# A change to a kernel

A Trainium2 kernel in raw Bass. Each change is traced through the code before it is run; then its result is given, and at the end why.

## The inputs

From the reference program:

~~~python
D_MODEL = 1024
BATCH = 1
SEQ = 1024
DEPTH = 1
CHUNK = 64
Q_BLOCK = 128
MEM_LEN = 256
NORM_EPS = 1e-6
MIX_WIDTH = D_MODEL
MLA_WIDTH = MIX_WIDTH // 2
RWKV_WIDTH = MIX_WIDTH - MLA_WIDTH
MLA_HEADS = 8
MLA_V_DIM = MLA_WIDTH // MLA_HEADS
MLA_NOPE_DIM = MLA_V_DIM
MLA_ROPE_DIM = MLA_NOPE_DIM // 2
MLA_Q_RANK = 3 * D_MODEL // 16
MLA_KV_RANK = D_MODEL // 8
ROPE_THETA = 10000.0
RWKV_HEAD = 64
RWKV_HEADS = RWKV_WIDTH // RWKV_HEAD
DECAY_RANK = 32
ICL_RANK = 32
GATE_RANK = 96
VRES_RANK = 32
GN_EPS = 64e-5
CA_HEADS = 4
CA_HEAD_DIM = D_MODEL // CA_HEADS
D_FF = 4 * D_MODEL
MLA_COLS = MLA_Q_RANK + MLA_KV_RANK + MLA_ROPE_DIM
RWKV_COLS0 = 3 * RWKV_WIDTH + DECAY_RANK + ICL_RANK + GATE_RANK
RWKV_COLS = RWKV_COLS0 + VRES_RANK
IN_COLS0 = MLA_COLS + RWKV_COLS0
IN_COLS = MLA_COLS + RWKV_COLS
kernel_name = "hybrid_mla_rwkv7_stream_encoder"
~~~

The reference program's inputs, by name, type and shape:

~~~text
x: float32 [1, 1024, 1024]
mem: float32 [1, 256, 1024]
positions: int32 [1, 1024]
mix_norm: float32 [1, 1024]
w_in_first: float32 [1024, 2048]
w_in_rest: float32 [0, 1024, 2080]
shift_mu_first: float32 [1696]
shift_mu_rest: float32 [0, 1728]
mla_q_norm: float32 [1, 192]
mla_w_uq: float32 [1, 192, 768]
mla_kv_norm: float32 [1, 128]
mla_w_ukv: float32 [1, 128, 1024]
mla_out_norm: float32 [1, 512]
rwkv_w0: float32 [1, 512]
rwkv_w2: float32 [1, 32, 512]
rwkv_a0: float32 [1, 512]
rwkv_a2: float32 [1, 32, 512]
rwkv_g2: float32 [1, 96, 512]
rwkv_v0: float32 [0, 512]
rwkv_v2: float32 [0, 32, 512]
rwkv_k_k: float32 [1, 512]
rwkv_k_a: float32 [1, 512]
rwkv_r_k: float32 [1, 8, 64]
rwkv_ln_w: float32 [1, 512]
rwkv_ln_b: float32 [1, 512]
w_out: float32 [1, 1024, 1024]
ca_norm: float32 [1, 1024]
mem_norm: float32 [1024]
ca_wq: float32 [1, 1024, 1024]
ca_wkv: float32 [1, 1024, 2048]
ca_wo: float32 [1, 1024, 1024]
mlp_norm: float32 [1, 1024]
mlp_w_up: float32 [1, 1024, 4096]
mlp_w_down: float32 [1, 4096, 1024]
final_norm: float32 [1024]
~~~

## The kernel

This version passes the check below. Parts that the changes do not touch are left out, as marked.

~~~python
from contextlib import ExitStack
import math
import numpy as np
import concourse.bass as bass
from concourse import mybir
F32 = mybir.dt.float32
F32R = mybir.dt.float32r
I32 = mybir.dt.int32
ACT = mybir.ActivationFunctionType
ALU = mybir.AluOpType
AX_X = mybir.AxisListType.X
P = 128
D = 1024
S = 1024
KT = D // P
NW = S // P
HALF = 512
MEM = 256
CH = 64
NC = S // CH
HD = 64
BLK = 16
LEVELS = 2
# ... lines 24 to 27 left out
PAIRS = 4
# ... lines 29 to 37 left out
T_CQ, T_CQWA, T_CKV, T_GK, T_R, T_K, T_V = 0, 1, 2, 3, 4, 8, 12
# ... lines 39 to 42 left out
C_ID, C_MS, C_ML, C_BQ, C_SEL, C_E1, C_E2, C_BO, C_BM, C_RA, C_RB = (
# ... lines 44 to 46 left out
NCON = 1942
SPARE = 1280
# ... lines 49 to 96 left out
SLOTS = 44
# ... lines 98 to 118 left out
        self.sem, self.names, self.n = semaphore, names, len(names)
# ... lines 120 to 124 left out
    def one(self, name):
        assert self.names[self.next % self.n] == name, (self.names[self.next % self.n], name)
        self.next += 1
        return 1
def build(nc, x_t, mem_t, pos, wall, vecs, con_d, headw, wv_d, lora_d, out_t):
    with ExitStack() as ctx:
# ... lines 131 to 143 left out
        proj, hid, sbx, memr = overlay(("proj", [P, 16, S], F32), ("hid", [P, KT, 2, S], F32R),
# ... lines 145 to 148 left out
        con = sb("con", [P, NCON + SPARE])
# ... lines 150 to 162 left out
        PS = ctx.enter_context(nc.psum_tensor("PS", [P, 8, HALF], F32))
        def two(b):
            return PS[:, b:b + 2, :].rearrange("p a n -> p (a n)")
        def win(w):
            return slice(P * w, P * w + P)
# ... lines 168 to 195 left out
        rAL = [hs_[:, t:t + S].rearrange("p (w h n) -> p w h n", w=NW, h=2) for t in (0, 3072)]
        rXX = [hs_[:, t:t + 2048].rearrange("p (a w h n) -> p a w h n", a=2, w=NW, h=2) for t in (1024, 5120)]
        rQ = [sc_w[:, P * n:P * n + P].rearrange("p (h n) -> p h n", h=2) for n in range(2)]
# ... lines 199 to 207 left out
        rST = tmp[:, :, :].rearrange("p a (c h n) -> p (a c) h n", h=2, n=HD)
# ... lines 209 to 215 left out
        def chunk(c):
            return slice(CH * c, CH * c + CH)
# ... lines 218 to 386 left out
        P_POOL = Steps(sem("prep_pool"), each(["rt", "kh", "bh"]))
        O_PE = Steps(sem("post_pe"), each(["vs0", "vs1", "lg0", "lg1"]))
        O_ACT = Steps(sem("post_act"), each(["ysq", "vl0", "vl1", "vf"]))
# ... lines 390 to 404 stand in the diff
                l_pe += [f"mn{v}" for v in ab]
                l_pool += [f"dg{v}" for v in ab]
                l_dve += [f"mt{p}_{g}"]
                for k in range(4):
                    c = 4 * g + k
                    if c < NC - 1:
                        l_dve += [f"st{p}_{c}"]
# ... lines 412 to 422 stand in the diff
                    l_pe += [f"akv{v}" for v in nx]
                    l_act += [f"akv{v}" for v in nx]
        L_PE, L_ACT, L_DVE, L_POOL = (Steps(sem("loop_pe"), l_pe), Steps(sem("loop_act"), l_act),
# ... lines 426 to 431 stand in the diff
                return ()
            if i < 9:
                return ((0,), (1,), (2,), (3, 4), (5, 6), (7, 8, 9), (10, 11), (12, 13, 14), (15, 16, 17))[i]
# ... lines 435 to 448 left out
        STEPS = (MP_ACT, MP_DVE, MP_PE, M_PE, M_ACT, M_DVE, M_POOL, P_PE, P_ACT, P_DVE, P_POOL, O_PE, O_ACT, O_DVE,
                 L_PE, L_ACT, L_DVE, L_POOL, C_PE, C_ACT, C_DVE, W_SUM, X_SUM, EV)
        block = ctx.enter_context(nc.Block())
        @block.sync
        def _(sp):
# ... lines 454 to 462 left out
            sp.dma_start(con[:, 0:NCON], con_d).then_inc(con_loaded, 16)
# ... lines 464 to 482 left out
            sp.dma_start(posi, pos.broadcast_to([P, S])).then_inc(pos_loaded, 16)
# ... lines 484 to 512 left out
            def inverse(n):
# ... lines 514 to 519 left out
                if n >= 2:
                    sp.wait_ge(L_PE.sem, L_PE.at(f"pg{n - 2}_{NW - 1}", -1))
# ... lines 522 to 542 left out
            sp.wait_ge(L_PE.sem, L_PE.at(f"tok2_{NW - 1}", -1))
# ... lines 544 to 548 left out
            def loop_read(name):
                sp.wait_ge(L_PE.sem, L_PE.at(name, -1))
# ... lines 551 to 619 left out
        def _(pool):
# ... lines 621 to 636 left out
            nc.gpsimd.memset(step[:, 0:S:CH], 0.0).then_inc(step_made, 1)
            split_weights(U_IN, 10)
            def pair_norm(p):
# ... lines 640 to 644 left out
                nc.gpsimd.tensor_tensor(mFac, mSq, con[:, C_NH:C_NH + 16], ALU.pow).then_inc(
                    M_POOL.sem, M_POOL.one(f"pw{p}"))
            def prep(n, s):
                i = n % 2
                wt = rW.rearrange("p (c t) -> p c t", c=NC)[:, :, CH - 1:CH].broadcast_to([P, NC, CH])
                if s == 17:
                    pool.wait_ge(P_ACT.sem, P_ACT.at(f"W_{n}", -1))
                    if n >= 2:
                        pool.wait_ge(L_PE.sem, L_PE.at(f"ry{n - 2}_{NW - 1}", -1))
# ... lines 654 to 665 left out
            def value_split(u):
                high, low = v_homes[u]
                pool.wait_ge(mv_loaded[u], 16)
                if u == 0:
                    pool.wait_ge(L_PE.sem, L_PE.at(f"tok2_{NW - 1}", -1))
                if u == 1:
                    pool.wait_ge(xn_ready, KT + 3)
                if u == 2:
                    pool.wait_ge(L_PE.sem, L_PE.at(f"tok3_{NW - 1}", -1))
# ... lines 675 to 684 left out
            for p in range(PAIRS):
# ... lines 686 to 688 left out
                if p == PAIRS - 2:
                    for s in range(SLOTS):
                        prep(0, s)
            for p in range(PAIRS):
                for g in range(NW // 2):
                    for k in range(2):
                        w, i = 2 * g + k, k
                        if w >= 2:
                            pool.wait_ge(L_DVE.sem, L_DVE.at(f"mt{p}_{w // 2 - 1}", -1))
                        elif p >= 1:
                            pool.wait_ge(L_DVE.sem, L_DVE.at(f"mt{p - 1}_{NW // 2 - 1}", -1))
                        if w == 0:
                            pool.wait_ge(P_ACT.sem, P_ACT.at(f"wt1_{p}", -1))
                            pool.wait_ge(rp_dve, RP_SET)
                        nc.gpsimd.tensor_tensor(
                            rDg[0:HD, 256 * i:256 * i + 256].rearrange("p (c h n) -> p c h n", c=2, h=2),
# ... lines 705 to 712 stand in the diff
            pool.wait_ge(L_PE.sem, L_PE.at(f"y{PAIRS - 1}_{NC - 1}", -1))
            split_weights(U_OUT, 10)
            for u in range(K_EARLY, KT):
# ... lines 716 to 725 left out
            for g in range(SLOT_END):
# ... lines 727 to 734 left out
                elif n and part == P1:
# ... lines 736 to 749 left out
        def _(pe):
# ... lines 751 to 849 left out
            def m_at(st, name):
                pe.wait_ge(st.sem, st.at(name, -1))
# ... lines 852 to 953 left out
            def r_at(st, name):
                pe.wait_ge(st.sem, st.at(name, -1))
# ... lines 956 to 959 left out
            def prep(n, s):
                i, wa, sem_ = n % 2, slice(64, P), P_PE.sem
                def one(name):
                    return P_PE.one(f"{name}_{n}")
# ... lines 964 to 1001 left out
                if s == BONUS:
                    r_at(P_DVE, f"rk_{n}")
                    block_sums(0, C_BO, proj[:, T_R + n, :], 7).then_inc(sem_, one("rk0"))
                if s == BONUS + 1:
                    r_at(P_DVE, f"bv0_{n}")
                    block_sums(1, C_BO, proj[:, T_R + n, :], 7).then_inc(sem_, one("rk1"))
            def post(m, s):
                y, sem_ = proj[:, T_R + m, :], O_PE.sem
                def one(name):
                    return O_PE.one(f"{name}_{m}")
# ... lines 1012 to 1019 left out
                if s == 16:
                    r_at(O_ACT, f"vl1_{m}")
                    pe.wait_ge(gate_loaded, 16 * (m + 1))
                    low_rank(lora_g[m % 2][0:96], slice(0, 96), T_GK, 6, 0).then_inc(sem_, one("lg0"))
                if s == 17:
                    if m < PAIRS - 1:
                        r_at(O_DVE, f"out0_{m}")
                    low_rank(lora_g[m % 2][0:96], slice(0, 96), T_GK, 6 if m < PAIRS - 1 else 0, 1).then_inc(sem_, one("lg1"))
            def scores(p, w):
# ... lines 1029 to 1033 left out
                if w % 2:
                    r_at(L_DVE, f"sc{p}_{w - 1}")
                elif w >= 2:
                    r_at(L_DVE, f"mt{p}_{w // 2 - 1}")
                elif p >= 1:
                    r_at(L_DVE, f"mt{p - 1}_{NW // 2 - 1}")
                for h, c in ((0, 0), (1, 1), (0, 1), (1, 0)):
                    rows = slice(HD * h, HD * h + HD)
                    nc.tensor.matmul(PS[chunk(c), h, 0:CH], rB[i][rows, win(w)][:, chunk(c)], rAR[i][rows, w, 1, chunk(c)],
                                     start=True, stop=True)
                    last = nc.tensor.matmul(PS[chunk(c), h, CH:3 * CH].rearrange("p (a n) -> p a n", a=2),
                                            proj[rows, T_K + p, win(w)][:, chunk(c)], rAR[i][rows, w, :, chunk(c)],
                                            start=True, stop=True)
                last.then_inc(L_PE.sem, L_PE.one(f"sc{p}_{w}"))
            def tokens(p, w):
# ... lines 1049 to 1051 left out
                r_at(L_DVE, f"sc{p}_{w + 1 - w % 2}")
                nc.tensor.transpose(PS[:, b, 0:P], rAR[i][:, w, 0, :], ident)
                nc.tensor.transpose(PS[:, b, P:2 * P], rBh[i][:, win(w)], ident)
                nc.tensor.transpose(PS[:, b, 2 * P:3 * P], rKh[i][:, win(w)], ident)
                nc.tensor.matmul(PS[:, b, 3 * P:4 * P], proj[:, T_V + p, win(w)], con[:, C_CV:C_CV + P],
                                 start=True, stop=True).then_inc(
                    L_PE.sem, L_PE.one(f"tok{p}_{w}"))
            def a_v(p, w):
                s = w % 2
                r_at(L_ACT, f"vz{p}_{w}")
                for h in range(2):
                    for c in range(2):
                        last = nc.tensor.matmul(PS[chunk(c), s, HD * h:HD * h + HD], rSC[s][chunk(c), h, 1, :],
                                                rVZ[s][chunk(c), h, HD:P], start=True, stop=True)
                last.then_inc(L_PE.sem, L_PE.one(f"akv{p}_{w}"))
            def double_q(lv, p, w):
# ... lines 1068 to 1077 stand in the diff
                    for c in range(2):
                        last = nc.tensor.matmul(PS[chunk(c), 2 + 2 * s, CH * h:CH * h + CH], rAL[p % 2][chunk(c), w, h, :],
                                                rXX[p % 2][chunk(c), 1, w, h, :], start=True, stop=True)
                last.then_inc(L_PE.sem, L_PE.one(f"q{lv}_{p}_{w}"))
# ... lines 1082 to 1100 stand in the diff
                s = w % 2
                r_at(L_ACT, f"akv{p}_{w}")
                r_at(L_DVE, f"z{LEVELS - 1}_{p}_{w}")
                for h in range(2):
                    for c in range(2):
                        last = nc.tensor.matmul(PS[chunk(c), 2 + 2 * s, win(h)], rXX[p % 2][chunk(c), 1, w, h, :],
                                                rAG[s][chunk(c), h, :], start=True, stop=True)
                last.then_inc(L_PE.sem, L_PE.one(f"pg{p}_{w}"))
# ... lines 1109 to 1114 stand in the diff
                    def to_y(c):
                        return PS[HD:P, 2 + 2 * s + c, CH * h:CH * h + CH]
                    def from_b(c, to, cols):
                        nc.tensor.matmul(to, rPG[s][chunk(c), h, cols], rSC[s][chunk(c), h, 0, :], start=True, stop=False)
                    def from_k(c):
                        nc.tensor.matmul(to_y(c), rVZ[s][chunk(c), h, HD:P], rSC[s][chunk(c), h, 2, :], start=False, stop=True)
                    from_b(0, to_r(0), slice(0, HD))
                    from_b(1, to_y(1), slice(HD, P))
                    from_b(1, to_r(1), slice(0, HD))
                    from_b(0, to_y(0), slice(HD, P))
                    from_k(0)
                    from_k(1)
                    for c in range(2):
                        last = nc.tensor.matmul(to_r(c), con[:, C_SEL + CH * h:C_SEL + CH * h + CH],
                                                rAR[p % 2][:, w, 1, chunk(c)], start=False, stop=True)
                last.then_inc(L_PE.sem, L_PE.one(f"ry{p}_{w}"))
            def carry(p, w):
                s = w % 2
                for h in range(2):
                    hc = slice(HD * h, HD * h + HD)
                    to = slice(P * s + HD * h, P * s + HD * h + HD)
                    def take(c, cols, left, k, start, stop):
                        return nc.tensor.matmul(PS[cols, c, to], left[chunk(c), h, cols], rBK[s][chunk(c), k, hc],
                                                start=start, stop=stop)
                    low, high = slice(0, HD), slice(HD, P)
# ... lines 1140 to 1145 left out
                last.then_inc(L_PE.sem, L_PE.one(f"mn{p}_{w}"))
            def state(p, c):
                s = c // 2 % 2
                r_at(L_DVE, f"mt{p}_{c // 4}")
                r_at(L_ACT, f"ry{p}_{c // 2}")
                if c >= 1:
# ... lines 1152 to 1172 stand in the diff
                    attention_end(s)
                if p < PAIRS - 1:
                    prep(p + 1, s)
                elif s == 9:
                    memory_sums()
            def memory_sums():
                r_at(P_DVE, f"bv1_{PAIRS - 1}")
                for kt in range(KT):
                    pe.wait_ge(mm_act, kt // 4 + 1)
                    last = nc.tensor.matmul(PS[:, 7, 0:MEM], con[:, C_ONE:C_ONE + 1].broadcast_to([P, P]),
# ... lines 1183 to 1185 left out
            def memory_values(u):
                high, low = v_homes[u % 3]
                if u < V_EARLY:
                    pe.wait_ge(mv_first_rest, u + 1)
                else:
                    pe.wait_ge(mv_rest, u - V_EARLY + 1)
# ... lines 1192 to 1198 stand in the diff
                        for half in range(2):
                            last = nc.tensor.matmul(PS[:, V_BANKS[t][half], :], memn(u, a)[:, win(t)], w[:, halves(half)],
                                                    start=(u == 0 and a == 0 and w is high), stop=(u == KT - 1 and a == 1))
                last.then_inc(mv_done, 1)
            def memory_keys(u):
# ... lines 1204 to 1210 left out
                for kt in range(KT):
                    for w, b in ((high, 0), (high, 1), (low, 0)):
                        last = nc.tensor.matmul(PS[:, 6 + u % 2, 0:MEM], w[:, win(kt)], memn(kt, b),
# ... lines 1214 to 1254 left out
                    if stage is scores and w or stage is tokens and not w:
                        keep_busy(2 + w, 2 * P)
                    stage(0, w)
# ... lines 1258 to 1274 stand in the diff
                        beside(p, t + 4 + k)
                    for k in range(4):
                        c = 4 * g + k
                        if k == 0:
                            outputs(p, c)
                        if c < NC - 1:
# ... lines 1281 to 1289 stand in the diff
            for u, s in enumerate((6, 7, 16, 17)):
                memory_values(u)
                post(PAIRS - 1, s)
# ... lines 1293 to 1308 left out
            def c_at(st, name):
                pe.wait_ge(st.sem, st.at(name, -1))
            def cscores(g):
# ... lines 1312 to 1316 left out
                for w in range(2):
                    for k in range(2):
                        last = nc.tensor.matmul(PS[:, 4 + g % 2, MEM * w:MEM * w + MEM], cQ[:, 2 * a + k, win(2 * j + w)],
# ... lines 1320 to 1418 left out
        def _(act):
# ... lines 1420 to 1424 left out
            def heads(n):
                for kt in range(KT):
                    act.wait_ge(scaled, KT * n + kt + 1)
                    nc.scalar.copy(xn[:, kt, 0, :], tmp[:, kt % 2, :]).then_inc(head_ready, 1)
# ... lines 1429 to 1446 left out
            nc.scalar.activation(mCos, mT[1], ACT.Sin, bias=con[:, C_PI2:C_PI2 + 1], scale=-1.0).then_inc(
                MP_ACT.sem, MP_ACT.one("cos"))
            act.wait_ge(acc_free, T_CQ + 3)
            nc.scalar.activation(mQ, proj[:, T_CQ, :], ACT.Square).then_inc(MP_ACT.sem, MP_ACT.one("sq1"))
            act.wait_ge(acc_free, T_CQWA + 3)
            nc.scalar.activation(mK[0:HD], proj[0:HD, T_CQWA, :], ACT.Square).then_inc(MP_ACT.sem, MP_ACT.one("sq2"))
            act.wait_ge(acc_free, T_CKV + 3)
            nc.scalar.activation(mP[0], proj[:, T_CKV, :], ACT.Square).then_inc(MP_ACT.sem, MP_ACT.one("sq3"))
            def latent_factor(bank, name, rows, dst):
                act.wait_ge(MP_PE.sem, MP_PE.at(f"s{name}", -1))
                nc.scalar.activation(dst, two(bank), ACT.Ln, bias=con[:, C_EPS:C_EPS + 1], scale=1.0 / rows).then_inc(
# ... lines 1458 to 1463 left out
            nc.scalar.activation(proj[64:96, T_CQWA, :], proj[64:96, T_CQWA, :], ACT.Tanh).then_inc(rp_act, 1)
            act.wait_ge(acc_free, T_GK + 3)
            nc.scalar.activation(proj[0:96, T_GK, :], proj[0:96, T_GK, :], ACT.Tanh, scale=0.5).then_inc(rp_act, 1)
            act.wait_ge(MP_DVE.sem, MP_DVE.at("kr", -1))
            act.wait_ge(MP_DVE.sem, MP_DVE.at("cq1", -1))
            nc.scalar.copy(cq_upper, proj[0:HD, T_CQWA, HALF:S]).then_inc(MP_ACT.sem, MP_ACT.one("cqu"))
            def m_at(st, name):
                act.wait_ge(st.sem, st.at(name, -1))
            def keys(h):
                m_at(M_PE, f"kp{h}")
                nc.scalar.copy(mK[0:HD, 0:HALF], PS[0:HD, 2, :])
                nc.scalar.copy(mK[0:HD, HALF:S], PS[HD:P, 3, :]).then_inc(M_ACT.sem, M_ACT.one(f"k{h}"))
            def values(p):
                m_at(M_PE, f"vp{p}")
                nc.scalar.copy(mV.rearrange("p w n -> p (w n)"), two(4)).then_inc(M_ACT.sem, M_ACT.one(f"v{p}"))
# ... lines 1479 to 1488 left out
            def turned(h, q):
# ... lines 1490 to 1494 left out
                nc.scalar.copy(mPT[q % 2][:, 0:P * (q + 1)], two(4)[:, 0:P * (q + 1)]).then_inc(
                    M_ACT.sem, M_ACT.one(f"t{h}_{q}"))
            def keep_other(h, j):
# ... lines 1498 to 1502 left out
                nc.scalar.copy(mO[h // 2 % 2][own, n * j:n * j + n], PS[other, 6, 0:n]).then_inc(
# ... lines 1504 to 1507 left out
            def r_at(st, name):
                act.wait_ge(st.sem, st.at(name, -1))
            def prep(n, s):
                i, sem_ = n % 2, P_ACT.sem
                def one(name):
                    return P_ACT.one(f"{name}_{n}")
# ... lines 1514 to 1523 left out
                if s == 5:
                    r_at(P_DVE, f"kk_{n}")
                    if n >= 2:
                        r_at(L_PE, f"tok{n - 2}_{NW - 1}")
                    nc.scalar.activation(rBh[i], rKK, ACT.Square).then_inc(sem_, one("kksq"))
                if s in (6, 7):
                    r_at(P_PE, f"ks{s - 6}_{n}")
                    if s == 6 and n >= 2:
                        r_at(L_PE, f"tok{n - 2}_{NW - 1}")
# ... lines 1533 to 1544 left out
                if s == 12:
                    if n >= 2:
                        r_at(L_POOL, f"dg{n - 2}_{NW - 1}")
                    wt = rW.rearrange("p (c t) -> p c t", c=NC)[:, :, CH - 1]
                    nc.scalar.copy(rWT[i][:, :, 0], wt[0:HD]).then_inc(sem_, one("wt0"))
                    nc.scalar.copy(rWT[i][:, :, 1], wt[HD:P]).then_inc(sem_, one("wt1"))
                if s == 17:
                    r_at(P_DVE, f"nkk_{n}")
                    if n >= 2:
                        r_at(L_PE, f"tok{n - 2}_{NW - 1}")
                    nc.scalar.copy(rAR[i][:, :, 0, :].rearrange("p w (c t) -> p w c t", c=2)[:, :, :, 0],
                                   rKK.rearrange("p (w c t) -> p w c t", w=NW, c=2)[:, :, :, 0]).then_inc(
# ... lines 1557 to 1563 stand in the diff
                if s in (6, 7):
                    r_at(O_PE, f"vs{s - 6}_{m}")
                    nc.scalar.activation(rSq[:, halves(s - 6)], PS[:, 6, :], ACT.Ln, bias=con[:, C_GE:C_GE + 1]).then_inc(
# ... lines 1567 to 1570 left out
            def tokens(p, w):
                s = w % 2
                tok = PS[:, s, :].rearrange("p (k h n) -> p k h n", k=4, h=2)
                r_at(L_PE, f"tok{p}_{w}")
                nc.scalar.copy(rAG[s][:, :, 0:HD], tok[:, 0]).then_inc(L_ACT.sem, L_ACT.one(f"ag{p}_{w}"))
                nc.scalar.copy(rBK[s].rearrange("p k (h n) -> p k h n", h=2), tok[:, 1:3]).then_inc(
                    L_ACT.sem, L_ACT.one(f"bk{p}_{w}"))
                nc.scalar.copy(rVZ[s][:, :, HD:P], tok[:, 3]).then_inc(L_ACT.sem, L_ACT.one(f"vz{p}_{w}"))
            def a_v(p, w):
                s = w % 2
                r_at(L_PE, f"akv{p}_{w}")
# ... lines 1582 to 1587 stand in the diff
                    prep(p + 1, s)
                else:
                    memory_step(s)
            def mixed_high(i):
# ... lines 1592 to 1602 left out
                nc.scalar.copy(xn[:, at, 0, :], mixed(kt)).then_inc(head_ready, 1)
            def memory_high(k):
                act.wait_ge(mm_dve, 2 * k + 2)
                r_at(O_DVE, f"yb_{1 if k < 3 else 2}")
                nc.scalar.copy(mem_tiles[k][:, :, 0, :], mem_raw[k // 2][:, HALF * (k % 2):HALF * (k % 2) + HALF].rearrange(
                    "p (k t) -> p k t", k=2)).then_inc(mn_head, 1)
            def memory_step(s):
# ... lines 1610 to 1614 left out
                if s == 10:
                    act.wait_ge(mm_pe, 1)
                    nc.scalar.activation(mem_rs, PS[:, 7, 0:MEM], ACT.Ln, bias=con[:, C_EPS:C_EPS + 1],
# ... lines 1618 to 1632 left out
            def value_high(u):
                act.wait_ge(mv_loaded[u], 16)
                act.wait_ge(mv_done, u - 2)
                nc.scalar.copy(v_homes[u % 3][0], v_raw[u]).then_inc(mv_head, 1)
            def value_out(k):
                t, half = k // 2, k % 2
                act.wait_ge(mv_done, KT)
                nc.scalar.copy(cV[:, t, halves(half)], PS[:, V_BANKS[t][half], :]).then_inc(mv_out, 1)
            def key_high(u):
# ... lines 1642 to 1644 left out
                nc.scalar.copy(k_homes[u][0], k_raw[u % 3]).then_inc(mk_head, 1)
            def key_out(u):
                act.wait_ge(mk_done, u + 1)
                nc.scalar.copy(cK[:, u, :], PS[:, 6 + u % 2, 0:MEM]).then_inc(mk_out, 1)
# ... lines 1649 to 1667 left out
                if h % 2 == 1 and h < MLA_HEADS - 1:
                    values(h // 2 + 1)
            for w in range(2):
# ... lines 1671 to 1682 stand in the diff
                            L_ACT.sem, L_ACT.one(f"pg{p}_{w}"))
                    beside(p, t + 4)
                    for w in ab:
                        r_at(L_PE, f"ry{p}_{w}")
                        nc.scalar.copy(rRY[w % 2].rearrange("p c h n -> p c (h n)"), PS[:, 2 + 2 * (w % 2):4 + 2 * (w % 2), 0:P]).then_inc(
                            L_ACT.sem, L_ACT.one(f"ry{p}_{w}"))
# ... lines 1689 to 1702 stand in the diff
            post(PAIRS - 1, 2)
            mixed_high(6)
            value_high(3)
# ... lines 1706 to 1726 left out
            for kt in range(KT):
                act.wait_ge(scaled, KT + kt + 1)
                nc.scalar.copy(xn[:, kt, 0, :], tmp[:, kt % 2, :]).then_inc(head_ready, 1)
                if 1 <= kt <= 4:
                    key_out(kt + 3)
            with act.Fori(0, 4) as i:
                for k in range(2):
                    act.wait_ge(acc_ready, 2 * i + (U_Q + k + 3))
                    nc.scalar.copy(cQ[:, bass.ds(2 * i + k, 1), :].rearrange("p a t -> p (a t)"),
# ... lines 1736 to 1754 left out
            def w_high(g):
# ... lines 1756 to 1774 left out
                nc.scalar.copy(w_split_of(g)[:, 0, :], w_source(g)).then_inc(mw_head, 1)
            def x_high(d):
# ... lines 1777 to 1788 left out
                nc.scalar.copy(x_split_of(d)[:, 0, :], x_source(d)).then_inc(mx_head, 1)
            def x_stage(d):
                act.wait_ge(mx_rest, d - 1) if d >= 2 else None
                nc.scalar.copy(PS[:, PS_BANKS + d % 2, :], x_source(d)).then_inc(mx_staged, 1)
            def keep(g):
                n, part, j = part_of(g)
                if part == P1:
# ... lines 1796 to 1804 left out
                    nc.scalar.copy(home, PS[:, g % PS_BANKS, :]).then_inc(part_kept, 1)
# ... lines 1806 to 1855 left out
        def _(dve):
# ... lines 1857 to 1897 left out
            nc.vector.tensor_copy(mask_row[:, 0:P], con[0:1, C_RA:C_RA + P]).then_inc(mask_made, 1)
            nc.vector.tensor_copy(mask_row[:, P:2 * P], con[0:1, C_RB:C_RB + P]).then_inc(mask_made, 1)
            def evict(u, first, n, src, ready, count, freed, parts):
# ... lines 1901 to 1907 left out
                nc.vector.scalar_tensor_tensor(proj[:, t, first + 1:first + 1 + m], src[:, 0:m], vec[:, V_MU + t:V_MU + t + 1],
                                               proj[:, t, first + 1:first + 1 + m], ALU.mult, ALU.add).then_inc(freed, 1)
# ... lines 1910 to 1962 left out
            nc.vector.tensor_scalar(proj[0:96, T_GK, :], proj[0:96, T_GK, :], 0.5, 0.5, ALU.mult, ALU.add).then_inc(
# ... lines 1964 to 1968 left out
            def m_at(st, name):
                dve.wait_ge(st.sem, st.at(name, -1))
# ... lines 1971 to 2002 left out
            def r_at(st, name):
                dve.wait_ge(st.sem, st.at(name, -1))
            def halves(k):
                return slice(HALF * k, HALF * k + HALF)
            def prep(n, s):
# ... lines 2008 to 2080 left out
                if s in SUBST:
                    for j in SUBST[s]:
# ... lines 2083 to 2089 left out
                        r(nc.vector.tensor_tensor(part, bA[:, j + 1:BLK, j:j + 1].broadcast_to(shape),
                                                  bX[:, j:j + 1, 0:j + 1].broadcast_to(shape), ALU.mult), f"xm{j}")
# ... lines 2092 to 2096 left out
            def post(m, s):
                y = proj[:, T_R + m, :]
# ... lines 2099 to 2116 left out
            def masked_scores(p, w):
                s = w % 2
                r_at(L_PE, f"sc{p}_{w}")
                nc.vector.tensor_tensor(rSC[s].rearrange("p h k n -> p h (k n)"), PS[:, 0:2, 0:3 * CH],
# ... lines 2121 to 2126 stand in the diff
                    attention_end(s)
                if p < PAIRS - 1:
                    prep(p + 1, s)
                else:
                    memory_step(s)
# ... lines 2132 to 2207 left out
            nc.vector.tensor_copy(rST[HD:P], ident[HD:P, HD:P].rearrange("p (a b n) -> p a b n", a=1, b=1)
                                  .broadcast_to([HD, NC, 2, HD])).then_inc(rp_dve, 1)
            nc.vector.memset(rST[0:HD, 0], 0.0).then_inc(rp_dve, 1)
# ... lines 2211 to 2237 stand in the diff
                    r_at(L_PE, f"mn{p}_{ab[1]}")
                    nc.vector.tensor_tensor(
                        rMT.rearrange("p (s c n) -> p c s n", s=2, c=2),
                        PS[:, 0:2, 0:256].rearrange("p c (s n) -> p c s n", s=2),
                        rDg.rearrange("p (s c n) -> p c s n", s=2, c=2), ALU.add).then_inc(
                        L_DVE.sem, L_DVE.one(f"mt{p}_{g}"))
                    beside(p, t + 6)
                    for k in range(4):
                        c = 4 * g + k
# ... lines 2247 to 2257 stand in the diff
            post(PAIRS - 1, 15)
            value_low(5)
            post(PAIRS - 1, 16)
# ... lines 2261 to 2283 left out
            def crow_max(g):
                cols = slice(2 * (g % 8), 2 * (g % 8) + 2)
# ... lines 2286 to 2526 left out
        for st in STEPS:
# ... lines 2528 to 2596 left out
~~~

## The check

Each version is built for the chip and then run in the instruction-level simulator with its race detector on. The run must end, and the outputs must be finite and agree with the reference within bounds. A version can fail by a data race, a semaphore race, a deadlock, NaN or inf, wrong values, a read of memory that it has not written, or a refusal by the build. The simulator fills memory that was never written with NaN and refuses most reads of bytes that still belong to an earlier tile.

## Change 1, to the kernel above

~~~diff
--- before.py
+++ after.py
@@ -390,15 +390,15 @@
         O_DVE = Steps(sem("post_dve"), each(["yn", "yb", "out0", "out1"]))
         l_pe, l_act, l_dve, l_pool = ["sc0_0", "sc0_1", "tok0_0", "tok0_1", "akv0_0", "akv0_1"], [], ["sc0_0", "sc0_1"], []
         l_act += [f"{x}0_{w}" for w in range(2) for x in ("ag", "bk", "vz")] + [f"akv0_{w}" for w in range(2)]
+        for lv in range(LEVELS):
+            for x in ("q", "z"):
+                l_pe += [f"{x}{lv}_0_{w}" for w in range(2)]
+                l_dve += [f"{x}{lv}_0_{w}" for w in range(2)]
         for p in range(PAIRS):
             for g in range(NW // 2):
                 ab = [f"{p}_{2 * g + k}" for k in range(2)]
                 more = g < NW // 2 - 1 or p < PAIRS - 1
                 nx = [f"{p}_{2 * g + 2 + k}" if g < NW // 2 - 1 else f"{p + 1}_{k}" for k in range(2)]
-                for lv in range(LEVELS):
-                    for x in ("q", "z"):
-                        l_pe += [f"{x}{lv}_{v}" for v in ab]
-                        l_dve += [f"{x}{lv}_{v}" for v in ab]
                 for x in ("pg", "ry"):
                     l_pe += [f"{x}{v}" for v in ab]
                     l_act += [f"{x}{v}" for v in ab]
@@ -412,11 +412,13 @@
                     l_pe += ([f"y{p}_{c}", f"st{p}_{c}"] if k == 0 else
                              [f"st{p}_{c}", f"y{p}_{c}"] if c < NC - 1 else [f"y{p}_{c}"])
                     if more:
-                        l_pe += [f"sc{nx[k]}" if k < 2 else f"tok{nx[k - 2]}"]
+                        doubling = [f"{'qz'[k % 2]}{k // 2}_{v}" for v in nx]
+                        l_pe += doubling + [f"sc{nx[k]}" if k < 2 else f"tok{nx[k - 2]}"]
+                        l_dve += doubling
                     if more and k < 2:
                         l_dve += [f"sc{nx[k]}"]
-                    if k % 2:
-                        l_act += [f"y{ab[k // 2]}"]
+                    if k == 3:
+                        l_act += [f"y{p}_{g}"]
                     if more and k >= 2:
                         l_act += [f"{x}{nx[k - 2]}" for x in ("ag", "bk", "vz")]
                 if more:
@@ -426,6 +428,10 @@
                                       Steps(sem("loop_dve"), l_dve), Steps(sem("loop_pool"), l_pool))
         def following(p, g, k):
             return (p, 2 * g + 2 + k) if g < NW // 2 - 1 else (p + 1, k)
+        def places(g, k):
+            return range(11 * g + 7 + 2 * k, 11 * g + 9 + 2 * k)
+        def place_of(p, s):
+            return (p, s) if s < SLOTS else (p + 1, s - SLOTS)
         def beside_heads(h, q):
             i = 9 * (h - BESIDE) + q
             if h < BESIDE:
@@ -705,8 +711,8 @@
                             ident[0:HD, 0:HD].rearrange("p (a b n) -> p a b n", a=1, b=1).broadcast_to([HD, 2, 2, HD]),
                             rWT[p % 2][:, 2 * w:2 * w + 2].rearrange("p c (h n) -> p c h n", n=1).broadcast_to(
                                 [HD, 2, 2, HD]), ALU.mult).then_inc(L_POOL.sem, L_POOL.one(f"dg{p}_{w}"))
-                    for s in range(11 * g, 11 * g + 11):
-                        if p < PAIRS - 1:
+                    for s in range(11 * g + 4 * (g > 0), 11 * g + 15):
+                        if p < PAIRS - 1 and s < SLOTS:
                             prep(p + 1, s)
                     if p == PAIRS - 1 and g >= 1:
                         value_split(g - 1)
@@ -1068,10 +1074,6 @@
                 s = w % 2
                 if lv == 0:
                     pe.wait_ge(xx_loaded[w // 4], 64 * (p + 1))
-                    if w >= 2:
-                        r_at(L_DVE, f"st{p}_{2 * (w - 2) + 1}")
-                    elif p >= 1:
-                        r_at(L_DVE, f"st{p - 1}_{NC - 3 + w}")
                 else:
                     r_at(L_DVE, f"z{lv - 1}_{p}_{w}")
                 for h in range(2):
@@ -1082,19 +1084,14 @@
             def double_z(lv, p, w):
                 s = w % 2
                 r_at(L_DVE, f"q{lv}_{p}_{w}")
-                if lv == 0:
-                    if w >= 2:
-                        r_at(L_ACT, f"y{p}_{w - 2}")
-                    elif p >= 1:
-                        r_at(L_ACT, f"y{p - 1}_{NW - 2 + w}")
                 if lv < LEVELS - 1:
                     for h in range(2):
                         for c in range(2):
-                            nc.tensor.matmul(PS[chunk(c), 3 + 2 * s, CH * h:CH * h + CH], rQ[s][chunk(c), h, :],
+                            nc.tensor.matmul(PS[chunk(c), 2 + 2 * s, P + CH * h:P + CH * h + CH], rQ[s][chunk(c), h, :],
                                              rXX[p % 2][chunk(c), 0, w, h, :], start=True, stop=True)
                 for h in range(2):
                     for c in range(2):
-                        last = nc.tensor.matmul(PS[chunk(c), 3 + 2 * s, P + CH * h:P + CH * h + CH],
+                        last = nc.tensor.matmul(PS[chunk(c), 2 + 2 * s, 2 * P + CH * h:2 * P + CH * h + CH],
                                                 rXX[p % 2][chunk(c), 0, w, h, :], rQ[s][chunk(c), h, :], start=True, stop=True)
                 last.then_inc(L_PE.sem, L_PE.one(f"z{lv}_{p}_{w}"))
             def solve(p, w):
@@ -1109,6 +1106,10 @@
             def local(p, w):
                 s = w % 2
                 r_at(L_ACT, f"pg{p}_{w}")
+                if s and (p or w > 1):
+                    r_at(L_ACT, f"y{p}_{w // 2 - 1}" if w > 1 else f"y{p - 1}_{NW // 2 - 1}")
+                if not s and (p or w):
+                    r_at(L_DVE, f"st{p}_{2 * w - 1}" if w else f"st{p - 1}_{NC - 2}")
                 for h in range(2):
                     def to_r(c):
                         return PS[0:HD, 2 + 2 * s + c, CH * h:CH * h + CH]
@@ -1152,21 +1153,24 @@
                     r_at(L_DVE, f"st{p}_{c - 1}")
                 mt = rMT[:, 256 * s:256 * s + 256].rearrange("p (c h n) -> p c h n", c=2, h=2)
                 for h in range(2):
-                    last = nc.tensor.matmul(PS[0:HD, 2 + 2 * s, HD * h:HD * h + HD], mt[:, c % 2, h, :],
+                    last = nc.tensor.matmul(PS[0:HD, 3, HD * h:HD * h + HD], mt[:, c % 2, h, :],
                                             rST[:, c, h, :], start=True, stop=True)
                 last.then_inc(L_PE.sem, L_PE.one(f"st{p}_{c}"))
             def outputs(p, c):
                 w = c // 2
                 s = w % 2
-                r_at(L_ACT, f"ry{p}_{w}")
+                r_at(L_ACT, f"ry{p}_{w + 1 - s}")
                 if c >= 1:
                     r_at(L_DVE, f"st{p}_{c - 1}")
-                cc = slice(CH * (c % 2), CH * (c % 2) + CH)
+                cc = slice(CH * (c % 4), CH * (c % 4) + CH)
                 for h in range(2):
-                    last = nc.tensor.matmul(PS[HD * h:HD * h + HD, 3 + 2 * s, cc], rST[:, c, h, :],
+                    last = nc.tensor.matmul(PS[HD * h:HD * h + HD, 5, cc], rST[:, c, h, :],
                                             rRY[s][:, c % 2, h, :], start=True, stop=True)
                 last.then_inc(L_PE.sem, L_PE.one(f"y{p}_{c}"))
             def beside(p, s):
+                p, s = place_of(p, s)
+                if p == PAIRS:
+                    return
                 if p >= 1:
                     post(p - 1, s - POST)
                 else:
@@ -1192,7 +1196,6 @@
                 pe.wait_ge(mn_rest, u // 2 + 1)
                 if u == 0:
                     pe.wait_ge(mm_act, 3)
-                    r_at(L_ACT, f"y{PAIRS - 1}_{NW - 2}")
                     r_at(L_DVE, f"st{PAIRS - 1}_{NC - 2}")
                 for t in range(2):
                     for a, w in ((0, high), (0, low), (1, high)):
@@ -1258,17 +1261,17 @@
             pe.wait_ge(rp_dve, RP_SET)
             for bank in (2, 4, 3):
                 keep_busy(bank, HALF)
+            for lv in range(LEVELS):
+                for w in range(2):
+                    double_q(lv, 0, w)
+                beside(0, 2 * lv)
+                for w in range(2):
+                    double_z(lv, 0, w)
+                beside(0, 2 * lv + 1)
             for p in range(PAIRS):
                 for g in range(NW // 2):
                     ab, t = (2 * g, 2 * g + 1), 11 * g
                     more = g < NW // 2 - 1 or p < PAIRS - 1
-                    for lv in range(LEVELS):
-                        for w in ab:
-                            double_q(lv, p, w)
-                        beside(p, t + 2 * lv)
-                        for w in ab:
-                            double_z(lv, p, w)
-                        beside(p, t + 2 * lv + 1)
                     for k, stage in enumerate((solve, local, carry)):
                         for w in ab:
                             stage(p, w)
@@ -1281,9 +1284,14 @@
                             state(p, c)
                         if k > 0:
                             outputs(p, c)
+                        first, second = places(g, k)
+                        if more:
+                            for n in range(2):
+                                (double_z if k % 2 else double_q)(k // 2, *following(p, g, n))
+                        beside(p, first)
                         if more:
                             (scores if k < 2 else tokens)(*following(p, g, k % 2))
-                        beside(p, t + 7 + k)
+                        beside(p, second)
                     if more:
                         for k in range(2):
                             a_v(*following(p, g, k))
@@ -1557,7 +1565,7 @@
                         sem_, one("afirst"))
             def post(m, s):
                 if s == 2:
-                    r_at(L_ACT, f"y{m}_{NW - 1}")
+                    r_at(L_ACT, f"y{m}_{NW // 2 - 1}")
                     if m >= 1:
                         r_at(O_DVE, f"out1_{m - 1}")
                     nc.scalar.activation(rSq, proj[:, T_R + m, :], ACT.Square).then_inc(O_ACT.sem, O_ACT.one(f"ysq_{m}"))
@@ -1582,6 +1590,9 @@
                 nc.scalar.copy(rAG[s][:, :, HD:P], PS[:, s, 0:P].rearrange("p (h n) -> p h n", h=2)).then_inc(
                     L_ACT.sem, L_ACT.one(f"akv{p}_{w}"))
             def beside(p, s):
+                p, s = place_of(p, s)
+                if p == PAIRS:
+                    return
                 if p >= 1:
                     post(p - 1, s - POST)
                 if p < PAIRS - 1:
@@ -1671,12 +1682,12 @@
                 tokens(0, w)
             for w in range(2):
                 a_v(0, w)
+            for s in range(4):
+                beside(0, s)
             for p in range(PAIRS):
                 for g in range(NW // 2):
                     ab, t = (2 * g, 2 * g + 1), 11 * g
                     more = g < NW // 2 - 1 or p < PAIRS - 1
-                    for s in range(t, t + 4):
-                        beside(p, s)
                     for w in ab:
                         r_at(L_PE, f"pg{p}_{w}")
                         nc.scalar.copy(rPG[w % 2].rearrange("p h n -> p (h n)"), PS[:, 2 + 2 * (w % 2), 0:256]).then_inc(
@@ -1689,14 +1700,15 @@
                     beside(p, t + 5)
                     beside(p, t + 6)
                     for k in range(4):
-                        if k % 2:
-                            w = ab[k // 2]
-                            r_at(L_PE, f"y{p}_{2 * w + 1}")
-                            nc.scalar.copy(proj[:, T_R + p, win(w)], PS[:, 3 + 2 * (w % 2), 0:P]).then_inc(
-                                L_ACT.sem, L_ACT.one(f"y{p}_{w}"))
+                        first, second = places(g, k)
+                        if k == 3:
+                            r_at(L_PE, f"y{p}_{4 * g + 3}")
+                            nc.scalar.copy(proj[:, T_R + p, 256 * g:256 * g + 256], PS[:, 5, 0:256]).then_inc(
+                                L_ACT.sem, L_ACT.one(f"y{p}_{g}"))
+                        beside(p, first)
                         if more and k >= 2:
                             tokens(*following(p, g, k - 2))
-                        beside(p, t + 7 + k)
+                        beside(p, second)
                     if more:
                         for k in range(2):
                             a_v(*following(p, g, k))
@@ -2121,6 +2133,9 @@
                                         con[:, C_MS:C_MS + 3 * CH].rearrange("p (a n) -> p a n", a=1).broadcast_to(
                                             [P, 2, 3 * CH]), ALU.mult).then_inc(L_DVE.sem, L_DVE.one(f"sc{p}_{w}"))
             def beside(p, s):
+                p, s = place_of(p, s)
+                if p == PAIRS:
+                    return
                 if p >= 1:
                     post(p - 1, s - POST)
                 else:
@@ -2211,27 +2226,31 @@
             for s in range(2):
                 nc.vector.memset(rVZ[s][:, :, 0:HD], 0.0).then_inc(rp_dve, 1)
             nc.vector.memset(ssum[HD:P, 0:512], 0.0).then_inc(rp_dve, 1)
+            def masked_q(lv, p, w):
+                s = w % 2
+                r_at(L_PE, f"q{lv}_{p}_{w}")
+                mask = con[:, C_BQ + CH * lv:C_BQ + CH * lv + CH].rearrange("p (a n) -> p a n", a=1)
+                nc.vector.tensor_tensor(rQ[s], PS[:, 2 + 2 * s, 0:P].rearrange("p (h n) -> p h n", h=2),
+                                        mask.broadcast_to([P, 2, CH]), ALU.mult).then_inc(
+                    L_DVE.sem, L_DVE.one(f"q{lv}_{p}_{w}"))
+            def added_z(lv, p, w):
+                s = w % 2
+                r_at(L_PE, f"z{lv}_{p}_{w}")
+                a0 = 0 if lv < LEVELS - 1 else 1
+                xx = rXX[p % 2][:, a0:2, w].rearrange("p a h n -> p a (h n)")
+                nc.vector.tensor_tensor(xx, PS[:, 2 + 2 * s, P * (1 + a0):3 * P].rearrange("p (a n) -> p a n", n=P),
+                                        xx, ALU.add).then_inc(L_DVE.sem, L_DVE.one(f"z{lv}_{p}_{w}"))
+            for lv in range(LEVELS):
+                for w in range(2):
+                    masked_q(lv, 0, w)
+                beside(0, 2 * lv)
+                for w in range(2):
+                    added_z(lv, 0, w)
+                beside(0, 2 * lv + 1)
             for p in range(PAIRS):
                 for g in range(NW // 2):
                     ab, t = (2 * g, 2 * g + 1), 11 * g
                     more = g < NW // 2 - 1 or p < PAIRS - 1
-                    for lv in range(LEVELS):
-                        for w in ab:
-                            s = w % 2
-                            r_at(L_PE, f"q{lv}_{p}_{w}")
-                            mask = con[:, C_BQ + CH * lv:C_BQ + CH * lv + CH].rearrange("p (a n) -> p a n", a=1)
-                            nc.vector.tensor_tensor(rQ[s], PS[:, 2 + 2 * s, 0:P].rearrange("p (h n) -> p h n", h=2),
-                                                    mask.broadcast_to([P, 2, CH]), ALU.mult).then_inc(
-                                L_DVE.sem, L_DVE.one(f"q{lv}_{p}_{w}"))
-                        beside(p, t + 2 * lv)
-                        for w in ab:
-                            s = w % 2
-                            r_at(L_PE, f"z{lv}_{p}_{w}")
-                            a0 = 0 if lv < LEVELS - 1 else 1
-                            xx = rXX[p % 2][:, a0:2, w].rearrange("p a h n -> p a (h n)")
-                            nc.vector.tensor_tensor(xx, PS[:, 3 + 2 * s, P * a0:2 * P].rearrange("p (a n) -> p a n", n=P),
-                                                    xx, ALU.add).then_inc(L_DVE.sem, L_DVE.one(f"z{lv}_{p}_{w}"))
-                        beside(p, t + 2 * lv + 1)
                     for s in (t + 4, t + 5):
                         beside(p, s)
                     r_at(L_POOL, f"dg{p}_{ab[1]}")
@@ -2247,11 +2266,16 @@
                         if c < NC - 1:
                             r_at(L_PE, f"st{p}_{c}")
                             nc.vector.tensor_copy(rST[0:HD, c + 1].rearrange("p h n -> p (h n)"),
-                                                  PS[0:HD, 2 + 2 * (c // 2 % 2), 0:P]).then_inc(
+                                                  PS[0:HD, 3, 0:P]).then_inc(
                                 L_DVE.sem, L_DVE.one(f"st{p}_{c}"))
+                        first, second = places(g, k)
+                        if more:
+                            for n in range(2):
+                                (added_z if k % 2 else masked_q)(k // 2, *following(p, g, n))
+                        beside(p, first)
                         if more and k < 2:
                             masked_scores(*following(p, g, k))
-                        beside(p, t + 7 + k)
+                        beside(p, second)
             mixed_low(6)
             value_low(3)
             value_low(4)
~~~

### Trace

1. The diff, in order.
 - Step lists: `q`/`z` names move out of the group head. Pair 0's windows 0 and 1 go first, and the following group's names go into k = 0..3. `L_ACT` `y` becomes one per group, `y{p}_{g}`.
 - `places` and `place_of` renumber side slots.
 - Pool: prep slots per group change.
 - PE `double_q`/`double_z`: waits removed. z output moves from bank 3+2s to columns 128:384 of bank 2+2s.
 - PE `local`: waits on `y` and `st` added.
 - PE `state` moves to bank 3, `outputs` to bank 5 with 256 columns.
 - PE `beside` uses `place_of`. `memory_values` loses its `y` wait. A prologue is added and doubling enters the k loop.
 - ACT: `post` wait renamed, prologue slots 0..3, one [P,256] copy from bank 5 per group.
 - DVE: `masked_q`/`added_z` become functions, with the same move; the state copy reads bank 3.

2. Do the `Steps.one` asserts follow the issue order? PE prologue: q0 w0,w1; z0; q1; z1, as listed. In a group: pg, ry, mn, then at k: state/outputs, `double_*`, scores or tokens. The list appends y/st, `doubling`, then sc/tok. For g=0, p=0, k=2 the names are `q1_0_2`, `q1_0_3`, matching `f"q{lv}_{p}_{w}"` with lv = k//2 = 1. DVE: mt, st, doubling, sc; the code gives copy, `masked_q`/`added_z`, `masked_scores`. ACT at k=3: `y`, then `ag, bk, vz`; the code copies y before `tokens`. At p=3, g=3, `more` is false and neither side adds any. All agree.

3. Side slots. g=0: prologue 0..3, then 4,5,6, then `places` 7..14. g=1: 15,16,17, then 18..25. g=3: 37,38,39, then 40..47, where 44..47 become (p+1, 0..3). The next pair starts at 4, so none is lost or doubled; p=4 returns. Pool: g=0 0..14, g=1 15..25, g=2 26..36, g=3 37..43 after `s < SLOTS`. Complete.

4. Banks 2 and 4 at `double_q` for the following group, k=0. Last foreign reader: the ACT `ry` copies of banks 2:4 and 4:6. `outputs(p, 4g)` is issued first and waits `ry{p}_{w + 1 - s}`; with w=2g, s=0 that is window 2g+1, the second `ry`, so both copies are finished. The removed `st` waits guarded state results in these banks, which now live in bank 3. Closed.

5. q and z sharing a bank: could PE write z while DVE reads q? `double_z` waits `r_at(L_DVE, f"q{lv}_{p}_{w}")`, and level 1 q waits `z0` of that window. `solve` waits `z1`. Windows 0 and 1 sit in banks 2 and 4, so one window's read and the other's write do not collide. Columns 0:128, 128:256 and 256:384 stay under 512. By the Trainium skill's PSUM page, start clears written bits over the bank and quadrant, not data; every doubling matmul is start and stop, so earlier results remain. DVE reads `P * (1 + a0):3 * P`: two blocks for level 0 and one for level 1, matching the writes.

6. Bank 3, state. State c waits `st{p}_{c-1}` on DVE. For c=0, p=1, `local` at w=0 already waited `st0_14`. For w=2, `local` waits `st{p}_3`; w=6, `st{p}_11`: exactly the preceding group's last state. The ACT `ry` reader is closed by step 4, since `outputs` precedes `state` at k=0.

7. Bank 5, outputs. Columns 64*(c%4): chunks 0..3 fill 0:256, rows by head. The copy to `256 * g:256 * g + 256` holds two windows, the old layout. ACT waits `y{p}_{4g+3}`, the last of PE's four. No ACT read lies among the four writes. The next writer is `local` at odd w: w=3 waits `y{p}_0`; w=7, `y{p}_2`; w=1 at p=1, `y0_3`. Right names.

8. SBUF lifetimes. `rQ[s]` at level 1 is rewritten after `q1` on PE; the skill's TensorE page says matmuls start and complete in program order, so z0's reads are over. `rXX` is updated after the z semaphore. `rRY` is rewritten after the next `ry`, later in PE order than the outputs. Where `rQ` lies beside neighbours in `sc_w` is not fully printed.

9. Prep slots 0..3 for p+2 now run during g=3 of p. Is a live buffer hit? By k=2, tokens and scores of p are over, and `local(p,7)` preceded the state whose copy DVE took at k=0; ACT has taken `ry`. Order among prep slots per engine is unchanged. Post: ACT slot 2 lies in k=3, after the `y` copy on the same queue, and `y{m}_{NW // 2 - 1}` is y_3.

10. Could the earlier `xx_loaded` wait deadlock? At g=3, k=0, `double_q` for p+1 needs 64*(p+2). If a substitution slot on DVE were 40 or above, DVE would sit in `masked_q` before it and nothing would move. The values in `SUBST` are left out, as is the sync queue's order. Slots through 39 are finished before k=0, and `inverse(p+1)`'s printed wait, `pg{p-1}_7`, is long past. No printed line makes the cycle.

11. Other waits around k. k=1: PE `double_z` needs DVE `masked_q` of k=0, which needs only PE's k=0 q. DVE `st` at k=1 needs PE's state, issued before `double_z`. `scores` precedes DVE `masked_scores` in both orders; ACT's y at k=3 needs outputs issued before PE's slots. No cycle.

12. `memory_values(0)` lost `y3_6`, which guarded bank 3. That bank's last reader is now `st3_14`, still waited. Bank 5's last copy was not awaited there before (old y of window 7 sat in bank 5), so the passing code could not have used bank 5 in `V_BANKS` at that point without a collision; bank 4's `ry` reader is closed by `outputs`.

13. Forecast: a pass. The riskiest new access is bank 5, shared by `outputs`, the ACT copy and odd-window `local`; `if s and (p or w > 1)` with its `y` wait closes it. The remaining doubt is the hidden `SUBST` range and sync order against the earlier `xx_loaded` wait, which would give a deadlock.

Verdict before the run: it passes the check (chance of passing: 80 in 100).

### Result

The version passed the check. It also gave the right result on a Trainium2 chip.

## Why change 1 passed

A near version failed with a data race:

~~~text
PsumBankConflict: PSUM bank conflict (core 0): DVE READ(PS) and the earlier PE WRITE(PS) both use PSUM bank 2, partitions 0-31, and nothing orders them: the earlier instruction is PE instruction #1917 and engine DVE is only synchronized with PE instructions through #1914.
Prior Instruction I-4014 :  PE Matmult out=[dt.float32@PS_set+1344:[[4096, 64], [1, 64]]] in=[dt.float32@H_set+2368:[[8192, 64], [1, 64]], dt.float32@H_set+320:[[8192, 64], [1, 64]]] start_tensor_calc=True stop_tensor_calc=True tile_size=(64, 64) tile_position=(0, 0) 
[cut]
~~~

From that version to this one (the hunks that bear on the fault; 9 others are left out):

~~~diff
--- before.py
+++ after.py
@@ -1079,5 +1079,5 @@
                 for h in range(2):
                     for c in range(2):
-                        last = nc.tensor.matmul(PS[chunk(c), 2 + 2 * s, 2 * P + CH * h:2 * P + CH * h + CH], rAL[p % 2][chunk(c), w, h, :],
+                        last = nc.tensor.matmul(PS[chunk(c), 2 + 2 * s, CH * h:CH * h + CH], rAL[p % 2][chunk(c), w, h, :],
                                                 rXX[p % 2][chunk(c), 1, w, h, :], start=True, stop=True)
                 last.then_inc(L_PE.sem, L_PE.one(f"q{lv}_{p}_{w}"))
@@ -1099,8 +1099,4 @@
                 r_at(L_ACT, f"akv{p}_{w}")
                 r_at(L_DVE, f"z{LEVELS - 1}_{p}_{w}")
-                if w >= 2:
-                    r_at(L_DVE, f"st{p}_{2 * (w - 2) + 1}")
-                elif p >= 1:
-                    r_at(L_DVE, f"st{p - 1}_{NC - 3 + w}")
                 for h in range(2):
                     for c in range(2):
@@ -1158,5 +1154,5 @@
                 mt = rMT[:, 256 * s:256 * s + 256].rearrange("p (c h n) -> p c h n", c=2, h=2)
                 for h in range(2):
-                    last = nc.tensor.matmul(PS[0:HD, 2 + 2 * s, HD * h:HD * h + HD], mt[:, c % 2, h, :],
+                    last = nc.tensor.matmul(PS[0:HD, 3, HD * h:HD * h + HD], mt[:, c % 2, h, :],
                                             rST[:, c, h, :], start=True, stop=True)
                 last.then_inc(L_PE.sem, L_PE.one(f"st{p}_{c}"))
@@ -2273,5 +2267,5 @@
                             r_at(L_PE, f"st{p}_{c}")
                             nc.vector.tensor_copy(rST[0:HD, c + 1].rearrange("p h n -> p (h n)"),
-                                                  PS[0:HD, 2 + 2 * (c // 2 % 2), 0:P]).then_inc(
+                                                  PS[0:HD, 3, 0:P]).then_inc(
                                 L_DVE.sem, L_DVE.one(f"st{p}_{c}"))
                         first, second = places(g, k)
~~~

The easiest place to break is k == 0: PE issues `state(p, 4g)`, then `double_q` of the following group's even window, which writes bank 2. DVE may still be copying the state. Here `state` writes `PS[0:HD, 3, ...]` and DVE reads `PS[0:HD, 3, 0:P]`, so the copy shares no bank with the doubling in banks 2 and 4. The `ry` readers of those banks are finished because `outputs` first waits `ry{p}_{w + 1 - s}`.

The near version kept state in `2 + 2 * s`. Its message places the PE write at 1344: bank 2 starts at 1024, and 320 is 2P + 64, so this is `double_q`, h=1, c=0, the third of its four matmuls. DVE is synchronized through #1914, three earlier, which fits the last state matmul it waits for. The DVE read is therefore likely the state copy of c = 4g; the message does not name it. Moving q to columns from 2P did not help: the Trainium skill's PSUM page counts collisions by bank and quadrant, not by column, and the message says the same. In the kernel before the change, `double_q` waited `st{p}_{2 * (w - 2) + 1}`; the near version had that wait only in `solve`, which is later.

The trace in hindsight. The forecast was right. Step 4 decided it: the removed `st` waits guarded state results "which now live in bank 3", and both `ry` copies are over before `double_q`. Step 6 closes bank 3 with the right indices: w=2 gives `st{p}_3`, w=6 gives `st{p}_11`. Step 13 names bank 5 as riskiest; the near run failed in bank 2.

Step 9's placing of post slot 2 rests on `POST`, step 10 on `SUBST` and the sync queue, and step 12 on `V_BANKS`, all left out. The pass settles step 10's deadlock doubt and shows no fault from the other two, though it does not show the values of `POST` or `V_BANKS`; the chip's right result agrees.

To carry over. When PE work is moved ahead to run beside another engine's copy out of PSUM, check that its target bank and quadrant differ from the copy's, or that a wait on that copy comes before the write; separate columns of one bank do not help.
